# A change to a kernel

A Trainium2 kernel in Tile. Each change is traced through the code before it is run; then its result is given, and at the end why.

## The inputs

From the reference program:

~~~python
D_MODEL = 1024
BATCH = 1
SEQ = 512
DEPTH = 1
GRID_W = 64
CTX_LEN = 256
HEAD_DIM = 64
N_HEADS = 16
N_KV_HEADS = 4
GROUP = N_HEADS // N_KV_HEADS
ATTN_W = N_HEADS * HEAD_DIM
KV_W = N_KV_HEADS * HEAD_DIM
WINDOW = 128
ATTN_BLOCK = 128
ATTN_SCALE = HEAD_DIM ** -0.5
ROPE_BASE = 10000.0
ROPE_PAIRS = HEAD_DIM // 4
POOL_WINDOWS = (2, 4, 8, 16)
N_POOL_GROUPS = len(POOL_WINDOWS)
POOL_W = D_MODEL
POOL_GROUP_W = POOL_W // N_POOL_GROUPS
IN_W = ATTN_W + 2 * KV_W + POOL_W + 2 * D_MODEL
SPLIT_POINTS = (ATTN_W, ATTN_W + KV_W, ATTN_W + 2 * KV_W,
                ATTN_W + 2 * KV_W + POOL_W, ATTN_W + 2 * KV_W + POOL_W + D_MODEL)
N_EXPERTS = 32
TOP_K = 4
D_FF = D_MODEL
SWIGLU_ALPHA = 1.702
SWIGLU_LIMIT = 7.0
EXPERT_BLOCK = 128
NORM_EPS = 1e-5
NEG_INF = -1e30
kernel_name = 'hybrid_dit_gqa_pool_moe_block'
_drawn_inputs = setup_inputs
def setup_inputs(seed: int = 0) -> dict:
    key = jax.random.key(seed)
    ks = jax.random.split(key, 24)
    def nrm(k, shape, scale):
        return jax.random.normal(k, shape, jnp.float32) * scale
    D = D_MODEL
    return {
        'x': nrm(ks[0], (BATCH, SEQ, D), 1.0),
        'c': nrm(ks[1], (BATCH, D), 1.0),
        'ctx': nrm(ks[2], (BATCH, CTX_LEN, D), 1.0),
        'c_ctx': nrm(ks[3], (D,), 1.0),
        'w_ada': nrm(ks[4], (DEPTH, D, 6 * D), 0.5 * D ** -0.5),
        'b_ada': nrm(ks[5], (DEPTH, 6 * D), 0.02),
        'norm1_g': 1.0 + nrm(ks[6], (DEPTH, D), 0.02),
        'norm2_g': 1.0 + nrm(ks[7], (DEPTH, D), 0.02),
        'w_in': nrm(ks[8], (DEPTH, D, IN_W), D ** -0.5),
        'b_in': nrm(ks[9], (DEPTH, IN_W), 0.02),
        'attn_sink': nrm(ks[10], (DEPTH, N_HEADS), 0.5),
        'w_pool': nrm(ks[11], (DEPTH, N_POOL_GROUPS, POOL_GROUP_W, POOL_GROUP_W), POOL_GROUP_W ** -0.5),
        'pool_scale': 1.0 + nrm(ks[12], (DEPTH, POOL_W), 0.02),
        'w_attn_br': nrm(ks[13], (DEPTH, ATTN_W, D), ATTN_W ** -0.5),
        'w_pool_br': nrm(ks[14], (DEPTH, POOL_W, D), POOL_W ** -0.5),
        'w_out': nrm(ks[15], (DEPTH, D, D), D ** -0.5),
        'w_router': nrm(ks[16], (DEPTH, D, N_EXPERTS), D ** -0.5),
        'b_router': nrm(ks[17], (DEPTH, N_EXPERTS), 0.01),
        'w_gu': nrm(ks[18], (DEPTH, N_EXPERTS, D, 2 * D_FF), D ** -0.5),
        'b_gu': nrm(ks[19], (DEPTH, N_EXPERTS, 2 * D_FF), 0.02),
        'w_down': nrm(ks[20], (DEPTH, N_EXPERTS, D_FF, D), D_FF ** -0.5),
        'b_down': nrm(ks[21], (DEPTH, N_EXPERTS, D), 0.02),
        'final_g': 1.0 + nrm(ks[22], (D,), 0.02),
    }
def setup_inputs(seed=0):
    import zlib
    import numpy as np
    out = dict(_drawn_inputs(seed))
    spreads = {}
    factors = {'ctx': 3.335,
     'norm1_g': 8.0,
     'norm2_g': 19.682,
     'b_in': 6.552,
     'attn_sink': 8.0,
     'pool_scale': 7.963,
     'b_router': 48.84,
     'b_gu': 42.091,
     'b_down': 64.0,
     'final_g': 8.326}
    for name, (base, spread) in spreads.items():
        noise = np.random.default_rng([zlib.crc32(name.encode()), seed]).standard_normal(out[name].shape)
        drawn = base * np.exp(spread * noise) if base else spread * noise
        out[name] = __import__('jax').numpy.asarray(drawn.astype(out[name].dtype))
    for name, factor in factors.items():
        out[name] = (out[name] * factor).astype(out[name].dtype)
    return out
~~~

## The kernel

This version passes the check below. Parts that the changes do not touch are left out, as marked.

~~~python
from functools import partial
from contextlib import ExitStack
import numpy as np
import concourse.bass as bass
import concourse.tile as tile
from concourse import mybir
from concourse._compat import with_exitstack
F32 = mybir.dt.float32
F32R = mybir.dt.float32r
BF = mybir.dt.bfloat16
I32 = mybir.dt.int32
U32 = mybir.dt.uint32
# ... lines 13 to 15 left out
P = 128
D = 1024
L = 512
LC = 256
KT = D // P
NT = L // P
NTC = LC // P
HD = 64
NKV = 4
# ... lines 25 to 27 left out
NE = 32
TOPK = 4
CAP = 96
NBL = -(-L // CAP) - 1
MAXB = L * TOPK // CAP
LIMIT = 7.0
ALPHA = 1.702
# ... lines 35 to 38 left out
OQ, OK, OV, OU, OGA, OGP = 0, 1024, 1280, 1536, 2560, 3584
R_C, R_CC, R_N1, R_PS, R_BIN, R_BADA, R_END = 0, 8, 16, 24, 32, 68, 108
def shape_constants():
    pos = np.arange(L)
# ... lines 43 to 54 left out
    for g, w in enumerate(POOL_W):
        lo = np.clip(pos - w // 2, 0, L)
        hi = np.clip(pos + w // 2, 0, L)
# ... lines 58 to 60 left out
def body(ctx, tc, x, c, cx, c_ctx, w_ada, b_ada, norm1_g, norm2_g, w_in, b_in, attn_sink, w_pool,
# ... lines 62 to 70 left out
    w_gu, b_gu, w_down, b_down = w_gu[0], b_gu[0], w_down[0], b_down[0]
    out = out[0]
    cp = ctx.enter_context(tc.tile_pool(name="cp", bufs=1))
    sp = ctx.enter_context(tc.tile_pool(name="sp", bufs=1))
    wk = ctx.enter_context(tc.tile_pool(name="wk", bufs=1))
    ps = ctx.enter_context(tc.tile_pool(name="ps", bufs=1, space=bass.MemoryType.PSUM))
    dp = ctx.enter_context(tc.tile_pool(name="dp", bufs=1, space=bass.MemoryType.DRAM))
    def slot(i, shape, dt, name):
        return sp.tile(shape, dt, tag=f"s{i}", name=name)
    wac = {"i": 0}
    def wa(shape, dt, name, i=None):
        if i is None:
            i = wac["i"] % 2
            wac["i"] += 1
        return wk.tile(shape, dt, tag=f"wa{i}", bufs=1, name=name)
    def wb(shape, dt, name):
        return wk.tile(shape, dt, tag="wb", bufs=5, name=name)
    def small(shape, dt, name, bufs=4):
        return wk.tile(shape, dt, tag=f"sm_{name}", bufs=bufs, name=name)
    def ps_s(name):
        return ps.tile([P, 1024], F32, tag="S", bufs=2, name=name)
# ... lines 92 to 97 left out
    def split(hi, lo, raw, eng="act"):
# ... lines 99 to 105 left out
    def mm3(o, lh, ll, rh, rl, n, last=True, first=True):
# ... lines 107 to 113 left out
    ident = cp.tile([P, P], F32, name="ident")
    dve.tensor_scalar(ident, jp, 0.0, None, op0=ALU.is_equal)
# ... lines 116 to 135 left out
        raw = slot(RD[ring["r"] % len(RD)], [P, KT, 256], F32, name)
# ... lines 137 to 139 left out
    def hw(shape, dt, name):
        return wk.tile(shape, dt, tag="hw", bufs=4, name=name)
    def halves(raw, m, eng="act"):
        hi = hw([P, KT, P], F32R, "whi")
        lo = hw([P, KT, P], F32R, "wlo")
# ... lines 145 to 160 left out
    bv = wk.tile([1, 256], F32, tag="tv", bufs=1, name="bv")
# ... lines 162 to 167 left out
        act.activation(t, pt, AF.Identity, bias=bcol(off, m), scale=1.0)
# ... lines 169 to 183 left out
    def x_load(i):
        src = x if i < 2 else cx
        r0 = i * 256 if i < 2 else 0
        nc.sync.dma_start(xt[i], src[r0:r0 + 256].rearrange("(t p) n -> p t n", p=P))
    def wada_load(j):
        for part in (1, 0):
            i = (13, 14, 15, "wa", "wa")[(2 * j + 1 - part) % 5]
            raw = wa([P, KT, 256], F32, "wada") if i == "wa" else slot(i, [P, KT, 256], F32, "wada")
            c0 = part * D + j * 256
# ... lines 193 to 203 left out
        raw = wad.pop((j, 1))
# ... lines 205 to 341 left out
    def k_mm(m):
        wh, wl = kw[m]
# ... lines 344 to 378 left out
    def ada_load(q, s_):
        c0 = 2 * D + q * 256
        raw = slot(s_, [P, KT, 256], F32, "wada2")
# ... lines 382 to 394 left out
    def ada_out(q, raw):
        part, cc = divmod(q, 4)
# ... lines 397 to 462 left out
    def b_out1(U):
        U["tv"] = wk.tile([64, L], F32, tag="tv", bufs=1, name="tv")
# ... lines 465 to 483 left out
    post, lazy, due, cnt = [], [], [], [0]
# ... lines 485 to 560 left out
    tiles, srcs = [], []
# ... lines 562 to 566 left out
    for g in range(NKV):
        if g + 1 < NKV:
            c0 = OQ + (g + 1) * 256
            add_pair(w_in[:, c0:c0 + 256], [q_epi(g + 1, m) for m in range(2)])
        for _ in range(2):
            c0 = (OGA, OGP)[gi // KT] + (gi % KT) * P
# ... lines 573 to 578 left out
    def s_split(i, part):
# ... lines 580 to 585 left out
        hi, lo = wsp[i]
        src = raws[r][:, k, m * P:(m + 1) * P]
        act.copy(hi[:, k], src)
        def f():
            pool.tensor_sub(lo[:, k], src, hi[:, k].bitcast(F32))
            if part == 1 and m == 1:
                s_load(r + 2)
            wdone[i] = wdone.get(i, 0) + 1
        f()
    def stream():
        for i, (r, m, epi) in enumerate(tiles):
            while wdone.get(i, 0) < 2:
                run_lazy(1)
            hi, lo = wsp.pop(i)
            pt = ps_b("PJ", "fps")
            n = 0
            for k in range(KT):
                for a, b in ((hi, hxa(0)), (lo, hxa(0)), (hi, hxa(1))):
# ... lines 604 to 623 left out
    at = [None] * NKV
    with tc.manual_schedule():
# ... lines 626 to 638 left out
        act.activation(es0, nsink[:, 0:1], AF.Exp, scale=1.0)
        kput1 = k_epi(1, *kp1)
        qp1 = q_mm(1, *wq1)
        qs_[0] = slot(18, [P, GRP, L], F32R, "qs")
# ... lines 643 to 649 left out
        due.extend((KD + i, f) for i, f in enumerate(kput1))
        st = stream()
        wtot = sum(FPW) * sum(UW.get(u, 1.0) for u in range(NU + 1))
        nmm, wsum, tot = 0, 0.0, len(tiles) * 3 * KT
        A = Bu = Bp = None
        for u in range(NU + 2):
            Bp, Bu, A = Bu, A, (unit(u) if u < NU else None)
            g, n = divmod(u, 4)
            if u < NU and n == 0:
                if g + 1 < NKV:
                    qs_[g + 1] = slot(18 + (g + 1) % 2, [P, GRP, L], F32R, "qs")
            for k in range(SL):
                run_post()
                if Bu and Bu["n"] == 0 and k == 3:
                    at[Bu["g"]] = slot(4 + Bu["g"], [P, 2, 2, L], F32R, f"at{Bu['g']}")
                if A and k < GRP:
                    A["S", k] = ps_s("S")
                    att_scores(A["S", k], qs_[g], A["g"], A["n"], k, A["lo"], A["nl"])
# ... lines 668 to 674 left out
                q = ada_at.get(u - 1)
                if k == 5 and q is not None:
# ... lines 677 to 683 left out
                if A and 1 <= k <= GRP:
                    a_exp(A, k - 1, A.pop(("S", k - 1)))
# ... lines 686 to 695 left out
                for d in [d for d in due if d[0] <= cnt[0]]:
                    lazy.append(d[1])
                    due.remove(d)
                if k == 5 and q is not None:
# ... lines 700 to 702 left out
                if k == 0 and q is not None:
                    for kk in ADN[k]:
                        ada_mul_d(araw[q], kk)
                q = ada_at.get(u)
                if k and q is not None:
                    if k == 3:
                        ada_mul_p(araw[q])
                    for kk in ADN[k]:
                        ada_mul_d(araw[q], kk)
                wsum += FPW[k] * UW.get(u, 1.0)
# ... lines 713 to 724 left out
        lazy.extend(f for _, f in due)
        run_lazy(99)
    qs = qs_[3]
    if "kk" in dbg:
        for v in range(2):
            nc.sync.dma_start(dbg["kk"][v, :, :, 0:L], kkx[v].bitcast(F32))
            nc.sync.dma_start(dbg["kk"][v, :, :, L:], kkc[:, v].bitcast(F32))
# ... lines 732 to 734 left out
    if "at" in dbg:
        for g in range(NKV):
            nc.sync.dma_start(dbg["at"][g], at[g].bitcast(F32))
        return
    def bc_row(ap1d, n):
        return bass.AP(tensor=ap1d.tensor, offset=ap1d.offset, ap=[[0, P], [1, n]])
    inv = [slot(("17a", "17b")[i], [P, 2, L], F32, "inv") for i in range(2)]
    for i in range(2):
        nc.sync.dma_start(inv[i].rearrange("p g l -> p (g l)"),
                          bass.AP(tensor=cinv_t.tensor, offset=cinv_t.offset + 2 * i * L, ap=[[0, P], [1, 2 * L]]))
    po = [None] * 4
    mix = []
    def mix_g(g, df, wph, wpl):
        pg = slot(13 + g, [P, 2, 2, L], F32R, f"po{g}")
        po[g] = pg
        for m in range(2):
            ms = slice(m * P, (m + 1) * P)
# ... lines 752 to 755 left out
            act.activation(pg[:, 0, m, :], pt, AF.Copy, bias=0.0, scale=sc)
            dve.scalar_tensor_tensor(pg[:, 1, m, :], pt, sc, pg[:, 0, m, :].bitcast(F32),
                                     op0=ALU.mult, op1=ALU.subtract)
    for g, w in list(enumerate(POOL_W))[::-1]:
        raw = load_w(w_in[:, OU + g * 256:OU + (g + 1) * 256], "wu_")
        wpr = wk.tile([P, 2, 256], F32, tag="pl", bufs=3, name="wpr")
        nc.sync.dma_start(wpr, w_pool[g].rearrange("(k p) n -> p k n", p=P))
        wph = wk.tile([P, 2, 256], F32R, tag="ph", bufs=3, name="wph")
        wpl = wk.tile([P, 2, 256], F32R, tag="pl", bufs=3, name="wpl")
        split(wph, wpl, wpr)
        df = slot(18 + g % 2, [P, 2, 2, L], F32R, "diff")
        for m in range(2):
            wh, wl = halves(raw, m)
            pt = ps_any("ups")
            mm3(pt, wh, wl, hxa(0), hxa(1), KT)
            buf = wa([P, 3, L + 2 * PAD], F32, "ubuf")
# ... lines 772 to 774 left out
            act.activation(up[:, PAD:PAD + L], pt, AF.Identity, bias=bcol(OU, 2 * g + m), scale=1.0)
# ... lines 776 to 788 left out
        if mix:
            mix.pop()()
# ... lines 791 to 793 left out
    rowb = [wa([P, 2, D], F32, f"rowb{i}") for i in range(2)]
    g1b, s2b, t2b = rowb[0][:, 0], rowb[0][:, 1], rowb[1][:, 0]
    mg0 = [slot(("17a", "17b")[v], [P, 2, L], F32R, f"mg0{v}") for v in range(2)]
    mg = [slot(18 + i, [P, 2, 2, L], F32R, f"mg{i}") for i in range(2)]
    mgx = [[wk.tile([P, L], F32R, tag=("ph", "pl")[v], bufs=3, name="mgx") for m in range(2)]
# ... lines 799 to 803 left out
    ga_t = [slot(i, [P, 4, L], F32, f"gatedA{i}") for i in range(2)]
    def br_load(c8):
        wbr, cc = (w_attn_br, w_pool_br)[c8 // 4], c8 % 4
        return load_w(wbr[:, cc * 256:(cc + 1) * 256], "wbr_")
    def br_gate(mm):
        sg_ = wb([P, L], F32, "sg")
# ... lines 810 to 818 left out
    def wo_load(i):
        src = w_out[:, i * 256:(i + 1) * 256]
        if i > 1:
            return load_w(src, "wo")
        raw = slot(2 + i, [P, KT, 256], F32, "wo")
        nc.sync.dma_start(raw, src.rearrange("(k p) n -> p k n", p=P))
        return raw
    def wo_split(i, j):
        if j == 0:
            wsh[i] = slot((4, 6, 2, 0)[i], [P, KT, 256], F32R, f"woh{i}")
            ws[i] = slot((5, 7, 3, 1)[i], [P, KT, 256], F32R, f"wol{i}")
        k = slice(4 * j, 4 * j + 4)
        split(wsh[i][:, k], ws[i][:, k], wor[i][:, k])
    raw, braw, sgs = None, br_load(0), br_gate(0)
    adas = {NADA: ada_load(NADA, 2), NADA + 1: ada_load(NADA + 1, 3)}
    for dst, part in ((g1b, 2), (t2b, 3)):
        nc.sync.dma_start(dst, bc_row(adad[part - 2], D))
    for i in range(2 * KT):
# ... lines 837 to 843 left out
        act.activation(sg_, sg_, AF.Sigmoid)
        wh, wl = halves(raw, i % 2)
        pt = ps_any("brps")
        src = at if i < KT else po
        mm3(pt, wh, wl, hsel(src, 0), hsel(src, 1), KT)
        (fin_a if i < KT else fin_p)(i % KT, pt, sg_)
        if i == 1:
            mix.pop()()
        if i == 4:
            nc.sync.dma_start(s2b, bc_row(adad[2], D))
# ... lines 854 to 863 left out
        if q < 16:
# ... lines 865 to 867 left out
            else:
                ada_out(q, adas.pop(q))
# ... lines 870 to 880 left out
    h2d = dp.tile([L, D], F32, name="h2d")
    acc = dp.tile([L, D], F32, name="acc")
    for j in range(2):
        wo_split(3, j)
    n2row = hw([P, D], F32, "n2row")
# ... lines 886 to 889 left out
    dve.tensor_scalar(s2b, s2b, 1.0, None, op0=ALU.add)
    nc.sync.dma_start(n2row, bc_row(norm2_g[0], D))
    dve.tensor_mul(s2b, s2b, n2row)
    iota32 = cp.tile([P, NE], F32, name="iota32")
    pool.iota(iota32, pattern=[[1, NE]], base=0, channel_multiplier=0, allow_small_or_imprecise_dtypes=True)
    iota128 = cp.tile([P, P], F32, name="iota128")
    pool.iota(iota128, pattern=[[1, P]], base=1, channel_multiplier=0, allow_small_or_imprecise_dtypes=True)
    pcol = cp.tile([NE, 1], F32, name="pcol")
    pool.iota(pcol, pattern=[[0, 1]], base=0, channel_multiplier=1, allow_small_or_imprecise_dtypes=True)
    tokc = cp.tile([P, NT], F32, name="tokc")
    pool.iota(tokc, pattern=[[P, NT]], base=-int(BIG), channel_multiplier=1,
# ... lines 901 to 907 left out
    Mb = cp.tile([P, NT, NE], BF, name="Mb")
    G = cp.tile([P, NT, NE], F32, name="G")
    rank1 = cp.tile([P, NT, NE], F32, name="rank1")
    ss4 = cp.tile([P, NT, 4], F32, name="ss4")
    ss2 = cp.tile([P, NT], F32, name="ss2")
    rs2 = cp.tile([P, NT], F32, name="rs2")
    X1, H2, TK = [None] * NT, [None] * NT, [None] * NT
    ht = slot(16, [P, 2, KT, P], F32, "h2T")
    def w_load(t):
        xh = slot(13 + t % 3, [P, 2, D], F32, "xh")
        X1[t], H2[t] = xh[:, 0], xh[:, 1]
        nc.sync.dma_start(X1[t], x[t * P:(t + 1) * P])
    def n2_s(t, i):
        cs = slice(i * 256, (i + 1) * 256)
        dve.tensor_mul(H2[t][:, cs], X1[t][:, cs], s2b[:, cs])
    def w_out_q(t, i, late=False):
        ts, cs = slice(t * P, (t + 1) * P), slice(i * 256, (i + 1) * 256)
# ... lines 925 to 930 left out
        jk = wb([P, 256], F32, "jk")
# ... lines 932 to 937 left out
    def n2_h(t):
        h2 = H2[t]
        for i in range(2):
            cs = slice(i * L, (i + 1) * L)
            dve.scalar_tensor_tensor(h2[:, cs], h2[:, cs], rs2[:, t:t + 1], t2b[:, cs], op0=ALU.mult,
                                     op1=ALU.add)
# ... lines 944 to 947 left out
    def h2tr(t):
        h2, hv = H2[t], ht[:, t % 2]
        for i in range(2):
            pt = ps_s("h2ps")[:, 0:L]
            for k in range(4):
                pe.transpose(pt[:, k * P:(k + 1) * P], h2[:, (4 * i + k) * P:(4 * i + k + 1) * P], ident)
            act.copy(hv[:, 4 * i:4 * i + 4, :].rearrange("p k t -> p (k t)"), pt)
    def lgt(t):
# ... lines 956 to 959 left out
        lt_ = wk.tile([NE, P], F32, tag="ot", bufs=1, name="lgT")
        act.activation(lt_, pl_[0:NE, 0:P], AF.Identity, bias=br, scale=1.0)
        TK[t] = pl_, lt_
    def lgt_t(t):
        pl_, lt_ = TK[t]
        pe.transpose(pl_[:, P:P + NE], lt_, ident[0:NE, 0:NE])
# ... lines 966 to 969 left out
    def topk(*ts):
# ... lines 971 to 973 left out
        for k, t in enumerate(ts):
# ... lines 975 to 977 left out
        dve.tensor_scalar(nv, v8[:, :, 0], -1.0, None, op0=ALU.mult)
        ex = small([P, 2, TOPK], F32, "ex", 2)[:, 0:n]
        sm = small([P, 2], F32, "sm", 2)[:, 0:n]
        for k in range(n):
            act.activation(ex[:, k], v8[:, k, 0:TOPK], AF.Exp, bias=nv[:, k:k + 1], scale=1.0,
                           accum_out=sm[:, k:k + 1])
        oh4 = wb([P, 2, TOPK, NE], F32, "oh4")[:, 0:n]
        for k in range(n):
            dve.tensor_tensor(oh4[:, k], iota32[:, None, :].to_broadcast([P, TOPK, NE]),
                              i8[:, k, 0:TOPK, None].to_broadcast([P, TOPK, NE]), op=ALU.is_equal)
# ... lines 988 to 991 left out
    def tab_rank(t, eng):
        oh4 = TK[t][5][:, 0]
        bt = tab["b", t] = wb([P, TOPK, 3, NE], F32R, "tabB")
        dve.tensor_scalar(bt[:, :, 0, :], oh4, tokc[:, t:t + 1], None, op0=ALU.mult)
        rj = small([P, TOPK], F32, "rj", 2)
        tmp = wb([P, TOPK, NE], F32, "tabR")
        dve.tensor_mul(tmp, oh4, rank1[:, t, None, :].to_broadcast([P, TOPK, NE]))
        dve.reduce_sum(rj, tmp, axis=AX.X)
        at_ = tab["a", t] = wb([P, TOPK, CAP], F32R, "tabA")
        for j in range(TOPK):
            eng.tensor_scalar(at_[:, j, :], iota128[:, 0:CAP], rj[:, j:j + 1], None, op0=ALU.is_equal)
    def gates(t):
        a, b, n, sm, ex, oh4 = TK[t]
        dve.reciprocal(sm, sm)
        dve.tensor_mul(ex, ex, sm[:, :, None].to_broadcast([P, n, TOPK]))
        dve.tensor_mul(oh4, oh4, ex[:, :, :, None].to_broadcast([P, n, TOPK, NE]))
# ... lines 1008 to 1013 left out
    def tab_mm(t):
# ... lines 1015 to 1017 left out
        for j in range(TOPK):
            pe.matmul(tab["ps"][0:CAP, 0:3 * NE], tab["a", t][:, j, :],
                      tab["b", t][:, j].rearrange("p c e -> p (c e)"),
                      start=t == 0 and j == 0, stop=t == NT - 1 and j == TOPK - 1)
    def tab_out():
        o = tab["ps"][0:CAP, 0:3 * NE].rearrange("p (c e) -> p c e", c=3)
        dve.tensor_scalar(igs[0:CAP], o[:, 0, :], BIG, None, op0=ALU.add)
    def tab_gt():
        o = tab["ps"][0:CAP, 0:3 * NE].rearrange("p (c e) -> p c e", c=3)
        dve.reduce_sum(gts[0:CAP], o[:, 1:3, :].rearrange("p c e -> p e c"), axis=AX.X)
        dve.tensor_scalar(ltok[0:CAP], o[:, 0, NE - 1:NE], BIG, None, op0=ALU.add)
    def rnk(t):
        pr = ps_any("rkps")
        for tt in range(t):
# ... lines 1032 to 1055 stand in the diff
    g2r = hw([P, D], F32, "g2r")
    nc.sync.dma_start(g2r, bc_row(adad[3], D))
    ltok = cp.tile([P, 1], F32, name="ltok")
    def gather(ig):
        xg = xgb[mr["x"] % 2][0:CAP]
        mr["x"] += 1
        pool.indirect_dma_start(out=xg, out_offset=None, in_=h2d,
                                in_offset=bass.IndirectOffsetOnAxis(ap=ig, axis=0),
                                bounds_check=L - 1, oob_is_err=False)
        return xg
    def dyn_gather(dr, dc):
        oh = wk.tile([P, NT, CAP], F32R, tag="ph", bufs=3, name="oh")
        for t in range(NT):
            pool.tensor_scalar(oh[:, t, :], iota128[:, 0:CAP], dr[:, t:t + 1], None, op0=ALU.is_equal)
        sl = ps_b("PT", "slps")
        for t in range(NT):
            pe.matmul(sl[0:CAP, 0:4], oh[:, t, :], dc[:, t, :], start=t == 0, stop=t == NT - 1)
        ig = small([P, 1], I32, "ig")[0:CAP]
        dve.tensor_scalar(ig, sl[0:CAP, 0:1], BIG, None, op0=ALU.add)
        gt = small([P, 1], F32, "gt")[0:CAP]
        dve.reduce_sum(gt, sl[0:CAP, 2:4], axis=AX.X)
        return gather(ig), ig, gt
    def trans_split(src, hi, lo):
        pt = ps_b("PT", "trps")
        for k in range(4):
            pe.transpose(pt[:, k * CAP:(k + 1) * CAP], src[:, k * P:(k + 1) * P], ident[0:CAP, 0:CAP])
        split(hi, lo, pt[:, 0:4 * CAP].rearrange("p (k s) -> p k s", k=4))
    def prep_x(xg, i, xT):
        ks = slice(4 * i, 4 * i + 4)
# ... lines 1085 to 1099 stand in the diff
                                compute_op=ALU.add)
    bdn = []
    idt = cp.tile([P, NT], I32, name="idt")
    pool.iota(idt, pattern=[[P, NT]], base=0, channel_multiplier=1)
    abt = {}
    def f_gT():
        for i in range(2):
            bdn.append(wk.tile([NE, L], F32, tag="pl", bufs=3, name="bdn"))
            nc.sync.dma_start(bdn[i], b_down[:, i * L:(i + 1) * L])
        abt["gT"] = wk.tile([NE, L], F32, tag="pl", bufs=3, name="gT")
        pt = ps_b("PT", "gTps")
        for t in range(NT):
            pe.transpose(pt[0:NE, t * P:(t + 1) * P], G[:, t, :], ident)
        act.copy(abt["gT"], pt[0:NE, :])
    def f_abm(t, i):
        pt = ps_b("PT", "abps")
        pe.matmul(pt, abt["gT"][:, t * P:(t + 1) * P], bdn[i], start=True, stop=True)
        abt["ps"] = pt
    def f_abv(t, i):
        if i == 0:
            abt["y"] = hw([P, D], F32, "y")
# ... lines 1121 to 1180 stand in the diff
        cs = slice(n * L, (n + 1) * L)
        dve.scalar_tensor_tensor(st["y"][:, cs], st["dn"][n], st["gt"], g2r[0:CAP, cs], op0=ALU.mult,
                                 op1=ALU.mult)
        if st is ST[-1]:
            act.copy(fin["y"][0:CAP, 0, cs], st["y"][:, cs])
            if n == 0:
                fin_lo(st, 0)
        elif n == 1:
# ... lines 1189 to 1200 stand in the diff
    def fin_lo(st, n):
        cs = slice(n * L, (n + 1) * L)
        dve.tensor_sub(fin["y"][0:CAP, 1, cs], st["y"][:, cs], fin["y"][0:CAP, 0, cs].bitcast(F32))
    def fin_add(i, t):
        cs = slice(i * L, (i + 1) * L)
        pt = ps_s("fin")[:, 0:L] if t % 2 else ps_b("PT", "fin")
        xt_ = fin["x"][t]
        for v in range(2):
            pe.matmul(pt, fin["o"][0:CAP, t * P:(t + 1) * P], fin["y"][0:CAP, v, cs], start=v == 0, stop=v == 1)
        dve.tensor_add(xt_[:, 0, cs], xt_[:, 0, cs], pt)
        act.activation(fin["j"][:, cs], xt_[:, 0, cs], AF.Square, accum_out=ss3[:, t, i:i + 1])
        if t == 3:
            pool.tensor_mul(xt_[:, 1, cs], xt_[:, 0, cs], fin["g"][:, cs])
    def fin_out():
        xs, ssum = fin["x"], small([P, NT], F32, "fsum", 2)
        dve.reduce_sum(ssum, ss3, axis=AX.X)
        rsqrt(rs3, ssum, NT, "fin")
        for t in (0, 3, 1, 2):
            if t == 3:
                act.activation(xs[t][:, 1], xs[t][:, 1], AF.Copy, scale=rs3[:, t:t + 1])
            else:
                dve.scalar_tensor_tensor(xs[t][:, 1], xs[t][:, 0], rs3[:, t:t + 1], fin["g"], op0=ALU.mult,
                                         op1=ALU.mult)
            nc.sync.dma_start(out[t * P:(t + 1) * P], xs[t][:, 1])
    def fin_rest(first):
        for t in range(2):
            fin_add(0, t)
        if first:
            fin_lo(ST[-1], 1)
# ... lines 1230 to 1234 left out
    ss3 = cp.tile([P, NT, 2], F32, name="ss3")
    rs3 = cp.tile([P, NT], F32, name="rs3")
    def fin_oh():
        it = wk.tile([P, L], F32, tag="pl", bufs=3, name="iota512")
        pool.iota(it, pattern=[[1, L]], base=0, channel_multiplier=0, allow_small_or_imprecise_dtypes=True)
        fin["o"] = wk.tile([P, L], F32R, tag="pl", bufs=3, name="ohT")
        dve.tensor_scalar(fin["o"][0:CAP], it[0:CAP], ltok[0:CAP], None, op0=ALU.is_equal)
    def f_gather(e):
        st = ST[e]
        st["iscat"], st["gt"] = igs[0:CAP, e:e + 1], gts[0:CAP, e:e + 1]
        st["xg"] = gather(st["iscat"])
    def f_x(st, i):
        if i == 0:
            st["xT"] = new_xT()
        prep_x(st["xg"], i, st["xT"])
# ... lines 1250 to 1252 left out
    def f_cm():
        lt["p"] = ps_b("PT", "cnt")
        for t in range(NT):
            pe.matmul(lt["p"][0:NE, 0:1], Mb[:, t, :], onesb[:, 0:1], start=t == 0, stop=t == NT - 1)
    def f_cv():
        lw = lt["lw"] = wk.tile([NE, P], F32, tag="ot", bufs=1, name="lw")
        cnt, nb, fl = lw[:, 0:1], lw[:, 1:2], lw[:, 3:3 + NBL]
        dve.tensor_copy(cnt, lt["p"][0:NE, 0:1])
        dve.tensor_scalar(fl, iota32[0:NE, 1:NBL + 1], float(CAP), None, op0=ALU.mult)
# ... lines 1262 to 1265 left out
    def f_sm():
# ... lines 1267 to 1269 left out
    def f_sv():
# ... lines 1271 to 1275 left out
        dve.tensor_scalar(d_, iota32[0:NE, 0:MAXB], stt, None, op0=ALU.subtract)
        dve.tensor_scalar(oh_, d_, nb, None, op0=ALU.is_lt)
        dve.scalar_tensor_tensor(oh_, d_, 0.0, oh_, op0=ALU.is_ge, op1=ALU.mult)
        dve.tensor_scalar(lw[:, 64:64 + MAXB], oh_, pcol, None, op0=ALU.mult)
        dve.tensor_scalar(d_, d_, 1.0, float(CAP), op0=ALU.add, op1=ALU.mult)
        dve.tensor_mul(lw[:, 64 + MAXB:64 + 2 * MAXB], d_, oh_)
    def f_lm():
        lt["p"] = ps_b("PT", "lst2")
        pe.matmul(lt["p"][:, 0:2 * MAXB], onesf[0:NE, :], lt["lw"][:, 64:64 + 2 * MAXB], start=True, stop=True)
    def f_lv():
        dve.tensor_copy(lst.rearrange("p a b -> p (a b)"), lt["p"][:, 0:2 * MAXB])
# ... lines 1287 to 1361 stand in the diff
        for t in range(3):
            w_load(t)
        for c in range(2):
            do_load(c)
        for q, (t, i) in enumerate(units):
            w_out_q(t, i, q >= 14)
            if q in (3, 7):
                n2_r(t)
                n2_h(t)
                acc_out(t)
                h2_out(t)
# ... lines 1373 to 1380 left out
            if q == 9:
                h2tr(1)
                do_load(2)
                do_load(3)
# ... lines 1385 to 1389 left out
            if q == 11:
                lgt(1)
                do_load(4)
                do_hi(0)
                do_lo(0, pool)
# ... lines 1395 to 1403 left out
            if q == 14:
                n2_h(2)
                do_load(5)
                do_load(6)
# ... lines 1408 to 1416 left out
        do_load(7)
        do_load(8)
        do_hi(1)
        do_lo(1, pool)
# ... lines 1421 to 1439 left out
        f_gather(0)
        f_gather(1)
        do_load(9)
        acc_out(3)
        bg_hi()
        tab_gt()
        do_lo(2)
        gates_g(2)
        gates_g(3)
        for i in range(2):
# ... lines 1450 to 1478 stand in the diff
            nc.sync.dma_start(brow, b_gu[bass.ds(e, 1), :])
            dr = wb([P, NT], F32, "dr")
            thr = wb([P, 1], F32, "thr")
            dve.tensor_copy(thr, lst[:, 1, bass.ds(it, 1)])
            dve.tensor_copy(dr, rank1.rearrange("p t e -> p e t")[:, bass.ds(e, 1), :])
            dve.tensor_scalar(dr, dr, thr, None, op0=ALU.subtract)
            dg = wb([P, NT], F32, "dg")
            dve.tensor_copy(dg, G.rearrange("p t e -> p e t")[:, bass.ds(e, 1), :])
            dc = wb([P, NT, 4], F32R, "dc")
            dve.tensor_copy(dc[:, :, 0], tokc)
            dve.tensor_scalar(dc[:, :, 1], tokc, 0.0, None, op0=ALU.mult)
            dve.tensor_copy(dc[:, :, 2], dg)
            dve.tensor_sub(dc[:, :, 3], dg, dc[:, :, 2].bitcast(F32))
            def dbias(o, c0):
                pe.matmul(o, ones1[:, 0:CAP], brow[:, c0:c0 + L], start=False, stop=True)
            xg, iscat, gt = dyn_gather(dr, dc)
            xT = new_xT()
# ... lines 1496 to 1509 stand in the diff
        'w_pool', 'pool_scale', 'w_attn_br', 'w_pool_br', 'w_out', 'w_router', 'b_router', 'w_gu', 'b_gu',
        'w_down', 'b_down', 'final_g']
_OUTS = [((1, L, D), 'float32')]
def kernel(**inputs):
    import concourse.bacc as bacc
    from concourse.bass_utils import run_bass_kernel_spmd
    nc = bacc.Bacc("TRN2", target_bir_lowering=False, num_devices=1)
    arrays, args = {}, []
    named = [(n, np.ascontiguousarray(inputs[n])) for n in _INS]
    named += list(zip(('rope', 'cinv'), shape_constants()))
    for name, a in named:
        arrays[f"in_{name}_dram"] = a
        args.append(nc.dram_tensor(f"in_{name}_dram", a.shape, mybir.dt.from_np(a.dtype),
                                   kind="ExternalInput").ap())
    for i, (shape, dtype) in enumerate(_OUTS):
        dt = mybir.dt.from_np(np.dtype(dtype))
        args.append(nc.dram_tensor(f"out_{i}_dram", shape, dt, kind="ExternalOutput").ap())
# ... lines 1527 to 1530 left out
~~~

## The check

Each version is built for the chip and then run in the instruction-level simulator with its race detector on. The run must end, and the outputs must be finite and agree with the reference within bounds. A version can fail by a data race, a semaphore race, a deadlock, NaN or inf, wrong values, a read of memory that it has not written, or a refusal by the build. The simulator fills memory that was never written with NaN and refuses most reads of bytes that still belong to an earlier tile. Tile gives a tile its slot at its first write; tiles of one tag take their slots in the order in which the code first writes them, while other ready work may be reordered; a deadlock over slots is found when the kernel is built. The race detector takes semaphore waits and drains, with what follows from them, as order. Queue order serves between TensorE's matmuls and transposes, except in the row-tile case below; on another engine it does not order a compute instruction's write after an earlier compute instruction's read, whatever the distance. It also counts as data races, when nothing orders them, two engines on one PSUM bank and 32-partition quadrant, reads included; two matmuls from different row tiles of one tiling mode into one bank and quadrant; and two Pool instructions in which different Q7 cores both read or both write the same 16 partitions, the cores being counted from each operand's start partition. A wait on an engine's compute instruction covers its earlier compute instructions. Most reads of SBUF or PSUM bytes last written under another tensor's name are refused, padding included.

## Change 1, to the kernel above

~~~diff
--- before.py
+++ after.py
@@ -1032,24 +1032,24 @@
             pe.matmul(pr[:, 0:NE], onesb, Mb[:, tt, :], start=tt == 0, stop=False)
         pe.matmul(pr[:, 0:NE], lstr, Mb[:, t, :], start=t == 0, stop=True)
         dve.scalar_tensor_tensor(rank1[:, t, :], pr[:, 0:NE], 1.0, Mb[:, t, :], op0=ALU.add, op1=ALU.mult)
-    RS, HS, LS = (9, "wa1", 4, 10, 5, 6, 3, 2), (7, 0, 1, 18), (14, 19, 16, 13)
-    R0 = (9, 10, 4, 5, 6, 3, 2)
+    RS, HS, LS = (9, 10, 4, 5, 6, 3, 2, "wa1"), (7, 0, 1, 18), (14, 19, 16)
     mr = {"r": 0, "h": 0, "x": 0}
     def mload(src):
-        r = mr["r"]
-        i = R0[r] if r < len(R0) else RS[(r - len(R0)) % len(RS)]
-        raw = wa([P, 4, L], F32, "mw", 1) if i == "wa1" else slot(i, [P, 4, L], F32, "mw")
+        i = RS[mr["r"] % len(RS)]
         mr["r"] += 1
+        raw = wa([P, 2, D], F32, "mw", 1) if i == "wa1" else slot(i, [P, 2, D], F32, "mw")
         nc.sync.dma_start(raw, src)
         return raw
+    def hi_lo():
+        h = mr["h"]
+        mr["h"] += 1
+        return (slot(HS[h % len(HS)], [P, 2, D], F32R, "mwh"), slot(LS[h % len(LS)], [P, 2, D], F32R, "mwl"))
     def msplit(raw):
-        hi = slot(HS[mr["h"] % len(HS)], [P, 4, L], F32R, "mwh")
-        lo = slot(LS[mr["h"] % len(LS)], [P, 4, L], F32R, "mwl")
-        mr["h"] += 1
+        hi, lo = hi_lo()
         split(hi, lo, raw)
         return hi, lo
-    selm = cp.tile([2 * NE, NE], F32R, name="selm")
-    dve.tensor_add(selm, ident[0:2 * NE, 0:NE], ident[0:2 * NE, NE:2 * NE])
+    selm = cp.tile([P, NE], F32R, name="selm")
+    dve.tensor_add(selm, ident[:, 0:NE], ident[:, NE:2 * NE])
     xgb = [hw([P, D], F32, f"xgb{i}") for i in range(2)]
     for i in range(2):
         pool.memset(xgb[i][0:CAP], 0.0)
@@ -1085,15 +1085,17 @@
         trans_split(xg[:, i * L:(i + 1) * L], xT[:, 0, ks, :], xT[:, 1, ks, :])
     def new_xT():
         return wa([P, 2, KT, CAP], F32R, "xT", 0)
-    def new_aT(j):
-        return slot(("17a", "17b")[j], [P, 2, 4, CAP], F32R, f"aT{j}")
-    def mm_chunk(o, lhs, kh, w, first, last):
+    def mm_chunk(os_, lhs, w, first, last, by_half=False):
         wh, wl = w
-        for k in range(4):
-            kk = 4 * kh + k
-            for a, b in ((0, wh), (1, wh), (0, wl)):
-                pe.matmul(o, lhs(a, kk), b[:, k, :], start=first and k == 0 and a == 0 and b is wh,
-                          stop=last and k == 3 and b is wl)
+        seq = [(k, a, b, j) for a, b in ((0, wh), (1, wh), (0, wl)) for k in range(2) for j in range(2)]
+        if by_half:
+            seq = sorted(seq, key=lambda x: x[3])
+        seen, left = set(), [x[3] for x in seq]
+        for k, a, b, j in seq:
+            left.remove(j)
+            pe.matmul(os_[j], lhs(a, k), b[:, k, j * L:(j + 1) * L], start=first and j not in seen,
+                      stop=last and j not in left)
+            seen.add(j)
     def scatter(y, iscat):
         pool.indirect_dma_start(out=acc, out_offset=bass.IndirectOffsetOnAxis(ap=iscat, axis=0),
                                 in_=y, in_offset=None, bounds_check=L - 1, oob_is_err=False,
@@ -1121,60 +1123,64 @@
         dve.tensor_mul(abt["y"][:, i * L:(i + 1) * L], abt["ps"], g2r[:, i * L:(i + 1) * L])
         if i:
             scatter(abt["y"], idt[:, t:t + 1])
-    def chunk_src(e, kind, j, kh):
-        if kind == "d":
-            src, c0 = w_down, j * L
-        else:
-            src, c0 = w_gu, (D if kind == "l" else 0) + j * L
-        rows = slice(kh * 512, (kh + 1) * 512)
+    def chunk_src(e, kind, kk):
+        src, c0 = (w_down, 0) if kind == "d" else (w_gu, D if kind == "l" else 0)
+        rows = slice(kk * 256, (kk + 1) * 256)
         if isinstance(e, int):
-            return src[e, rows, c0:c0 + L].rearrange("(k p) n -> p k n", p=P)
-        return src[bass.ds(e, 1), rows, c0:c0 + L].rearrange("o (k p) n -> p (o k) n", p=P)
+            return src[e, rows, c0:c0 + D].rearrange("(k p) n -> p k n", p=P)
+        return src[bass.ds(e, 1), rows, c0:c0 + D].rearrange("o (k p) n -> p (o k) n", p=P)
     bg = {}
     def bg_load():
-        bg["r"] = slot(18, [2 * NE, 2 * D], F32, "bgr")
+        bg["r"] = slot(18, [P, 2 * D], F32, "bgr")
+        pool.memset(bg["r"][2 * NE:], 0.0)
         for i in range(2):
             nc.sync.dma_start(bg["r"][i * NE:(i + 1) * NE, :], b_gu)
     def bg_hi():
-        bg["h"] = slot(15, [2 * NE, 2 * D], F32R, "bgh")
+        bg["h"] = slot(15, [P, 2 * D], F32R, "bgh")
         act.copy(bg["h"], bg["r"])
     def bg_lo():
         hl = slice(NE, 2 * NE)
         dve.tensor_sub(bg["h"][hl], bg["r"][hl], bg["h"][hl].bitcast(F32))
     def sbias(e):
         def f(o, c0):
-            pe.matmul(o, selm[:, e:e + 1].to_broadcast([2 * NE, CAP]), bg["h"][:, c0:c0 + L], start=False,
+            pe.matmul(o, selm[:, e:e + 1].to_broadcast([P, CAP]), bg["h"][:, c0:c0 + L], start=False,
                       stop=True)
         return f
-    def chunk_mm(st, kind, j, kh, w):
+    def chunk_mm(st, kind, kk, w):
+        first, last = kk == 0, kk == 3
         if kind == "d":
-            if kh == 0 and j == 0:
+            if first:
                 st["dn"] = [ps_b(("PV", "PJ")[q], "dn")[0:CAP] for q in range(2)]
-            mm_chunk(st["dn"][j], lambda a, kk: st["aT"][kh][:, a, kk - 4 * kh, :], kh, w, kh == 0, kh == 1)
+            mm_chunk(st["dn"], lambda a, k: st["aT"][kk // 2][:, a, kk % 2 * 2 + k, :], w, first, last,
+                     last and st is ST[-1])
             return
-        if kh == 0:
-            st[kind] = ps_s("gu")[0:CAP, 0:L]
-        mm_chunk(st[kind], lambda a, kk: st["xT"][:, a, kk, :], kh, w, kh == 0, False)
-        if kh == 1:
-            st["bias"](st[kind], (D if kind == "l" else 0) + j * L)
+        if first:
+            st[kind] = ps_s("gu")[0:CAP, :]
+        halves_ = [st[kind][:, j * L:(j + 1) * L] for j in range(2)]
+        mm_chunk(halves_, lambda a, k: st["xT"][:, a, 2 * kk + k, :], w, first, False)
+        if last:
+            for j in range(2):
+                st["bias"](halves_[j], (D if kind == "l" else 0) + j * L)
     def f_gm(st):
-        st["gm"] = wb([P, L], F32, "gm")[0:CAP]
+        gs = slot(13, [P, 2, D], F32, "gs")
+        st["gm"], st["sl"] = gs[0:CAP, 0], gs[0:CAP, 1]
         dve.tensor_scalar(st["gm"], st["g"], LIMIT, None, op0=ALU.min)
     def f_sgm(st):
-        st["sgm"] = wb([P, L], F32, "sgm")[0:CAP]
-        act.activation(st["sgm"], st["gm"], AF.Sigmoid, scale=ALPHA)
+        act.activation(st["sl"], st["gm"], AF.Sigmoid, scale=ALPHA)
     def f_gs(st):
-        dve.tensor_mul(st["gm"], st["gm"], st["sgm"])
+        dve.tensor_mul(st["gm"], st["gm"], st["sl"])
     def f_av(st):
-        ln = wb([P, L], F32, "ln")[0:CAP]
-        dve.tensor_scalar(ln, st["l"], LIMIT, -LIMIT, op0=ALU.min, op1=ALU.max)
-        st["av"] = wk.tile([P, L], F32, tag="tv", bufs=1, name="av")[0:CAP]
-        dve.scalar_tensor_tensor(st["av"], ln, 1.0, st["gm"], op0=ALU.add, op1=ALU.mult)
+        dve.tensor_scalar(st["sl"], st["l"], LIMIT, -LIMIT, op0=ALU.min, op1=ALU.max)
+        dve.scalar_tensor_tensor(st["gm"], st["sl"], 1.0, st["gm"], op0=ALU.add, op1=ALU.mult)
     def f_aT(st, j):
         if j == 0:
-            st["aT"] = [None, None]
-        st["aT"][j] = new_aT(j)
-        trans_split(st["av"], st["aT"][j][:, 0], st["aT"][j][:, 1])
+            if st is ST[-1]:
+                both = wa([P, 2, 2, 4, CAP], F32R, "aTe", 0)
+                st["aT"] = [both[:, 0], both[:, 1]]
+            else:
+                st["aT"] = [slot(i, [P, 2, 4, CAP], F32R, "aT") for i in ("17a", "17b")]
+        t = st["aT"][j]
+        trans_split(st["gm"][:, j * L:(j + 1) * L], t[:, 0], t[:, 1])
     def f_y(st, n):
         if n == 0:
             st["y"] = hw([P, D], F32, "y")[0:CAP]
@@ -1189,12 +1195,14 @@
             scatter(st["y"], st["iscat"])
     fin = {}
     def fin_load():
-        fin["y"] = slot(3, [P, 2, D], F32R, "yhl")
-        fin["g"] = slot(2, [P, D], F32, "fgr")
+        s_ = [RS[i % len(RS)] for i in range(nch - len(RS), nch)]
+        fin["free"] = s_[6:]
+        fin["y"] = slot(13, [P, 2, D], F32R, "yhl")
+        gj = slot(s_[3], [P, 2, D], F32, "fgj")
+        fin["g"], fin["j"] = gj[:, 0], gj[:, 1]
         nc.sync.dma_start(fin["g"], bc_row(final_g, D))
-        fin["j"] = slot(7, [P, D], F32, "fjk")
-        fin["x"] = [slot((4, 10, 5, 6)[t], [P, 2, D], F32, "fx") for t in range(NT)]
-        fx_load()
+        fin["x"] = [wa([P, 2, D], F32, "fx", 1) if i == "wa1" else slot(i, [P, 2, D], F32, "fx")
+                    for i in (s_[0], s_[1], s_[2], s_[4])]
     def fx_load():
         for t in range(NT):
             nc.sync.dma_start(fin["x"][t][:, 0], acc[t * P:(t + 1) * P])
@@ -1287,75 +1295,59 @@
         dve.tensor_copy(lsti[:, 0:MAXB], lt["p"][0:1, 0:MAXB])
     def f_regs():
         lt["n"] = nc.values_load(lsti[0:1, MAXB:MAXB + 1], min_val=0, max_val=MAXB)
-    GU = [(kind, j, kh) for j in range(2) for kind in "gl" for kh in range(2)]
-    DN = [("d", n, kh) for kh in range(2) for n in range(2)]
     ST = [dict(bias=sbias(e)) for e in range(NE)]
     chunks = []
-    for e in range(NE + 1):
-        if e < NE:
-            chunks += [(e,) + s_ for s_ in GU[0:2]]
-        if e > 0:
-            chunks += [(e - 1,) + s_ for s_ in DN[2:4]]
-        if e < NE:
-            chunks += [(e,) + s_ for s_ in GU[2:8] + DN[0:2]]
+    for e in range(NE):
+        chunks += [(e, kind, kk) for kind in "gl" for kk in range(4)]
+        if e:
+            chunks += [(e - 1, "d", kk) for kk in range(4)]
+    chunks += [(NE - 1, "d", kk) for kk in range(4)]
+    idx = {c: i for i, c in enumerate(chunks)}
+    nch = len(chunks)
     raws, spl = {}, {}
     def do_load(c):
-        if c < len(chunks):
+        if c < nch:
             raws[c] = mload(chunk_src(*chunks[c]))
     def do_hi(c):
-        if c < len(chunks):
+        if c < nch:
             raw = raws.pop(c)
-            hi = slot(HS[mr["h"] % len(HS)], [P, 4, L], F32R, "mwh")
-            lo = slot(LS[mr["h"] % len(LS)], [P, 4, L], F32R, "mwl")
-            mr["h"] += 1
+            hi, lo = hi_lo()
             act.copy(hi, raw)
             spl[c] = (hi, lo, raw)
     def do_lo(c, eng=dve):
-        if c < len(chunks):
+        if c < nch:
             hi, lo, raw = spl[c]
             eng.tensor_sub(lo, raw, hi.bitcast(F32))
     RGE = 12
-    PLO = (381,)
     due = {}
-    early = (f_gm, f_abv, f_cv, f_sv, f_lv)
     def at(c, fn, *a):
         due.setdefault(c, []).append((fn, a))
-    base = 0
     for e in range(NE):
-        st, n = ST[e], base
-        w = 2 if e else 0
-        pos = lambda s_: n + s_ - (0 if s_ < 2 else 2 - w)
-        nx = pos(12)
-        at(pos(2 if e else 4), f_gm, st), at(pos(2 if e else 4), f_sgm, st), at(pos(3 if e else 5), f_gs, st)
-        last = e == NE - 1
-        at(pos(6), f_av, st)
-        if not last:
-            at(pos(8), f_aT, st, 0)
-        at(pos(8), f_gm, st), at(pos(8), f_sgm, st), at(pos(9), f_gs, st)
-        if last:
-            at(pos(8), f_aT, st, 0)
-        at(pos(10), f_av, st)
-        at(pos(11) if last else nx, f_aT, st, 1)
-        at(nx + (1 if last else 3), f_y, st, 0), at(nx + (2 if last else 4), f_y, st, 1)
-        if not last:
-            at(pos(10), f_x, ST[e + 1], 0), at(pos(11), f_x, ST[e + 1], 1)
+        st = ST[e]
+        g, l, d = (idx[e, kind, 0] for kind in "gld")
+        at(g + 4, f_gm, st), at(g + 4, f_sgm, st), at(g + 5, f_gs, st)
+        at(l + 4, f_av, st)
+        t0 = idx[e + 1, "g", 0] if e + 1 < NE else l + 4
+        at(t0 + 1, f_aT, st, 0), at(t0 + 2, f_aT, st, 1)
+        at(d + 4, f_y, st, 0), at(d + 4, f_y, st, 1)
+        if e + 1 < NE:
+            x0 = idx[e - 1, "d", 0] if e else l + 4
+            at(x0 + (1 if e else 0), f_x, ST[e + 1], 0), at(x0 + (2 if e else 0), f_x, ST[e + 1], 1)
+        if e + 2 < NE:
+            at(g + 3, f_gather, e + 2)
         if e == 1:
-            at(pos(5), f_gT)
+            at(g + 1, f_gT)
         if 2 <= e < 2 + NT:
-            at(pos(5), f_abm, e - 2, 0), at(pos(7), f_abv, e - 2, 0)
-            at(pos(9), f_abm, e - 2, 1), at(pos(10), f_abv, e - 2, 1)
+            at(g + 1, f_abm, e - 2, 0), at(g + 3, f_abv, e - 2, 0)
+            at(l + 1, f_abm, e - 2, 1), at(l + 3, f_abv, e - 2, 1)
         if e == 8:
-            at(pos(5), f_cm), at(pos(7), f_cv), at(pos(9), f_sm), at(pos(10), f_sv)
+            at(g + 1, f_cm), at(g + 3, f_cv), at(l + 1, f_sm), at(l + 3, f_sv)
         if e == 9:
-            at(pos(5), f_lm), at(pos(7), f_lv)
+            at(g + 1, f_lm), at(g + 3, f_lv)
         if e == RGE:
-            at(pos(5), f_regs)
-        if e + 2 < NE:
-            at(pos(7), f_gather, e + 2)
-        if last:
-            at(nx, fin_oh), at(nx, fin_load)
-        base = nx
-    LR, LS_ = len(RS), len(HS) - 1
+            at(g + 1, f_regs)
+    at(nch - 6, fin_oh), at(nch - 5, fin_load), at(nch - 2, fx_load)
+    LS_ = len(HS) - 1
     with tc.manual_schedule():
         units = [(t, i) for t in range(2) for i in range(4)] + [(t, i) for i in range(2) for t in (2, 3)]
         units += [(t, i) for t in (2, 3) for i in (2, 3)]
@@ -1450,29 +1442,18 @@
             f_x(ST[0], i)
         bg_lo()
         do_load(10)
-        nc_ = len(chunks)
-        los = {c: [c + LS_] for c in range(nc_)}
-        los[nc_ - 5], los[nc_ - 4], los[nc_ - 3] = [], [nc_ - 2], [nc_ - 1]
-        for c in range(nc_ + 1):
+        for c in range(nch + 1):
             do_hi(c + LS_)
-            fs = due.pop(c, [])
-            tail = c >= nc_ - 8
-            for fn, a in fs:
-                if fn in early or tail:
-                    fn(*a)
-            for cc in los.get(c, []):
-                do_lo(cc, pool if cc in PLO else dve)
-            do_load(c + LS_ + LR)
-            for fn, a in fs:
-                if fn not in early and not tail:
-                    fn(*a)
-            if c < len(chunks):
-                e, kind, j, kh = chunks[c]
-                chunk_mm(ST[e], kind, j, kh, spl.pop(c)[0:2])
+            for fn, a in due.pop(c, []):
+                fn(*a)
+            do_lo(c + LS_)
+            do_load(c + LS_ + len(RS))
+            if c < nch:
+                e, kind, kk = chunks[c]
+                chunk_mm(ST[e], kind, kk, spl.pop(c)[0:2])
         fin_rest(True)
-        HS, LS, RS = (0, 1), LS[0:2], (9, 13)
+        HS, LS, RS = (0, 1), (14, 19), fin["free"]
         mr["r"] = 0
-        R0 = ()
         with tc.For_i(0, lt["n"], 1) as it:
             e = nc.values_load(lsti[0:1, bass.ds(it, 1)], min_val=0, max_val=NE - 1)
             brow = slot(15, [1, 2 * D], F32, "brow")
@@ -1496,14 +1477,18 @@
             for i in range(2):
                 prep_x(xg, i, xT)
             st = dict(xT=xT, iscat=iscat, gt=gt, bias=dbias)
-            for kind, j, kh in GU + DN:
-                chunk_mm(st, kind, j, kh, msplit(mload(chunk_src(e, kind, j, kh))))
-                if kind == "g" and kh == 1:
+            for kind in "gld":
+                for kk in range(4):
+                    chunk_mm(st, kind, kk, msplit(mload(chunk_src(e, kind, kk))))
+                if kind == "g":
                     f_gm(st), f_sgm(st), f_gs(st)
-                if kind == "l" and kh == 1:
-                    f_av(st), f_aT(st, j)
-                if kind == "d" and kh == 1:
-                    f_y(st, j)
+                for j in range(2):
+                    if kind == "l":
+                        if j == 0:
+                            f_av(st)
+                        f_aT(st, j)
+                    if kind == "d":
+                        f_y(st, j)
             fx_load()
             fin_rest(False)
 _INS = ['x', 'c', 'ctx', 'c_ctx', 'w_ada', 'b_ada', 'norm1_g', 'norm2_g', 'w_in', 'b_in', 'attn_sink',
~~~

### Trace

1. Hunks in order.
 - RS becomes 8 entries with "wa1" last, and R0 goes. LS shrinks to (14, 19, 16), with HS of 4. Raw tiles become [P, 2, D] and selm becomes [P, NE].
 - mm_chunk covers two k rows and two 512-column halves. new_aT goes.
 - bgr/bgh grow to 128 partitions, with a Pool memset of rows 64 to 127.
 - gu takes a whole S tile (two banks). gm/sl move from tags wb and tv to slot 13 ("gs"). The last aT goes to wa0.
 - fin tiles move: y to slot 13, g and j into one tile, x into recycled raw slots.
 - The chunk order, the due table and the loop order are new. fx_load moves to nch-2.
 - The dynamic loop gets HS (0, 1), LS (14, 19), RS = fin["free"], and calls f_gm and f_av on full rows and f_aT once per half.

2. Tile sizes. [P, 4, L] F32 is 4*512*4 = 8192 bytes per partition. [P, 2, D] is 2*1024*4 = 8192. No slot grows. The last aT is 2*2*4*96*4 = 6144 bytes, the same as xT's 2*8*96*4. selm grows only in partitions.

3. Bias operands. selm rows 64 to 127 are ident[:, 0:32] + ident[:, 32:64], which is zero there. bgr rows 0..63 come from two DMAs and rows 64..127 from the memset, then `act.copy(bg["h"], bg["r"])` covers all 128. Every byte of the K = 128 matmul is written before its read.

4. mm_chunk flags. At kk = 0, j = 0 starts once and j = 1 starts once, each in its own bank of the S tile: 1024 fp32 is 4 KiB, two banks. `seen` stops a second start. The bias matmul closes each half with start=False. For "d", kk // 2 selects aT[0] or aT[1], and kk % 2 * 2 + k runs 0..3. The k indices match rows kk*256 + k*128.

5. Raw rotation. Preloaded chunks 0..10 take 9, 10, 4, 5, 6, 3, 2, wa1, 9, 10, 4. do_load(8) reuses 9 after do_lo(0) at q 11, 9 reuses 10 after do_lo(1), and 10 reuses 4 after do_lo(2). In the loop, load c+11 follows lo(c+3) in the same slot. wa1 is now claimed by do_load(7) instead of do_load(8), but the two lines are adjacent, so no release lies between them.

6. Can three LS slots stand a lookahead of three? At c = 0, do_lo(3) claims slot 14 while chunk_mm(0) still has to read lo(0) there. DVE then waits for PE's chunk 0. That chunk needs hi(0), lo(0) and xT(0), all issued earlier on their engines. At a middle c the same holds: PE's chunk c depends on due functions placed before do_lo(c+3). This is a stall on a later instruction, with no cycle visible.

7. Expert order. For e = 0, g is 0..3 and l is 4..7. For e = 1 they are 8..15, and d of expert 0 is 16..19. aT(0) is at 9 and 10, and f_gm(1) at 12, so gs in slot 13 is free again. f_x(1) is at 8 and f_x(2) at 17 and 18, after xT(1)'s last read at 15. gather(3) at 11 follows f_x(1). These close.

8. PT banks. For e = 2, f_abm at g+1 leaves "abps" unread until f_abv at g+3, while f_aT(1, 1) at g+2 takes another PT tile. With one PT buffer that is a cycle. The definition of ps_b and its bufs stands in left-out lines, so this stays undecided.

9. Pool memset at start partition 64. Its core 0 writes partitions 64..79, where a full-height Pool write such as do_lo(1, pool) uses core 4. The call to bg_load is left out, so its neighbours cannot be fixed. A race here is possible only.

10. Tail. Chunks number 32*12 = 384. fin_load at 379 gives s_ = RS for 376..383 = (9, 10, 4, 5, 6, 3, 2, wa1). x takes 9, 10, 4, 6, the g/j tile takes 5, and free is (2, wa1). lo up to 381 is already issued, so those raws are released. The last aT in wa0 is written at 377 and 378, after xT(31)'s last read at 375. `fin["y"] = slot(13, ..., "yhl")` follows the last read of gs by transposes at 377 and 378, and f_y writes it at 384. This part holds.

11. Does yhl survive the dynamic loop? Each trip ends with `fx_load()` and `fin_rest(False)`. fin_rest opens unconditionally with `for t in range(2): fin_add(0, t)`, and fin_add runs `pe.matmul(pt, fin["o"]..., fin["y"][0:CAP, v, cs], ...)`. The last static expert's y is not scattered into acc, so each trip reads yhl again. It is written only before the loop.

12. Who else takes slot 13 inside the loop? After kind "g" the body calls f_gm(st), whose new first line is `gs = slot(13, [P, 2, D], F32, "gs")`, followed by a DVE write. Tag s13 sits in pool sp with bufs=1, so there is one slot. gs can be given it only after yhl is released, and yhl's accessors include the fin_add matmuls at the end of the same body.

13. Following the wait: fin_add on PE stands behind the "l" and "d" chunks of that body. The "d" chunks need aT, which needs transposes of st["gm"], which is gs. So gs's first write waits for yhl's last reader, while that reader stands behind matmuls that need gs. The order of first writes, yhl then gs, is fixed. DVE cannot skip this either, since f_gs and f_av consume gs. Before the change, y was in slot 3 and gm in tag wb, with loop slots (9, 13), (0, 1), (14, 19), so nothing met it.

14. Weighing. The slot 13 cycle depends only on printed lines and is met while the loop body is scheduled at build, whatever the trip count at run time. The PT question would give the same kind of failure, and the memset race would need a run. The forecast is a deadlock over slot 13 between gs and yhl.

Verdict before the run: it deadlocks (chance of passing: 5 in 100).

### Result

The version deadlocked.

~~~text
DeadlockException: Deadlock detected!
Tile gs_14697 (needed by I-14698, InstTensorScalarPtr from kernel.py::1167) is waiting for a slot of tag 's13' of pool 'sp' (bufs=1); all of that tag's slots are held by yhl_14399.
Tile mw_14738 (needed by I-14739, InstDMACopy from kernel.py::1041) is waiting for a slot of tag 's2' of pool 'sp' (bufs=1); all of that tag's slots are held by mw_14701.
If the tiles on a line above must be live at the same time, raise bufs= for their tag or give some of them another tag.
  line 1512, in kernel: with tile.TileContext(nc) as tc:
~~~

## Trying a fix

Steps 11 to 13 found this: gs_14697, needed by I-14698 at line 1167, waits for s13, held by yhl_14399. The s2 line follows: mw_14701's split stands behind that DVE write, so mw_14738 waits too. yhl needs a slot unused in the loop; s_[5] is 3.

~~~diff
--- before.py
+++ after.py
@@ -1198,5 +1198,5 @@
         s_ = [RS[i % len(RS)] for i in range(nch - len(RS), nch)]
         fin["free"] = s_[6:]
-        fin["y"] = slot(13, [P, 2, D], F32R, "yhl")
+        fin["y"] = slot(s_[5], [P, 2, D], F32R, "yhl")
         gj = slot(s_[3], [P, 2, D], F32, "fgj")
         fin["g"], fin["j"] = gj[:, 0], gj[:, 1]
~~~

Slot 3 last holds the raw tile of chunk 381, whose split is issued at 378, before yhl is written at 384. The loop uses 2, wa1, 0, 1, 14, 19, 15, 13, 17a and 17b, so yhl meets nobody, and its 8192 bytes fit. The build should now end. What remains is what the deadlock hid, chiefly the Pool memset at partition 64 of step 9, which may race with a full-height Pool write. Chance of passing: 62 in 100.

The patched version passed the check.

The run confirms that yhl in slot 3 ends the build and passes the check, though nothing ran on a chip. The patch cures the fault and gives up only yhl's place in slot 13. "The loop uses 2, wa1, 0, ..." is incomplete: it also uses wa0 and fin's 9, 10, 4, 6 and 5. The split's place on DVE rests on left-out lines. The feared memset race did not appear.

## Why change 1 failed

The deciding rule comes from Tile's slot release: a tile's release depends on all of its accessors, so a bufs=1 slot stays held until the last use, and a read inside a loop body counts although the write stands before the loop. The earlier kernel was protected because y had slot 3 and gm rotated in tag wb, neither claimed against the other in the loop.

On a chip. The build stops while the instructions are being ordered, so no program exists and nothing reaches a chip.

The trace in hindsight. The forecast was right, and by the real cause; steps 11 to 13 decided it. The counts of step 10 hold: 384 chunks, s_ = RS for 376 to 383, aT at 377 and 378.

Step 8 rested on the left-out `ps_b` and step 9 on the left-out `bg_load` call. The patched version keeps both the abps order and the 64-row memset and passes, so neither doubt is a fault under this check. It also keeps `do_lo` ahead of `chunk_mm` with three LS slots, which bears out step 6: a stall at most, and no cycle.

To carry over. When a change moves scratch tiles into a bufs=1 slot tag, list the tiles written before a dynamic loop and read inside it, and check that no tile first written in the body takes the same tag. The tile written before the loop keeps its slot until the loop ends, so one first written in the body, ahead of those reads or behind them, waits for that slot in vain and the build deadlocks.
